# A change to a kernel

A Trainium2 kernel in raw Bass. Each change is traced through the code before it is run; then its result is given, and at the end why.

## The inputs

From the reference program:

~~~python
D_MODEL = 1024
BATCH = 1
SEQ = 2048
DEPTH = 1
DEC_BATCH = 8
DEC_SEQ = 8
PAST_LEN = 8192
PAGE_SIZE = 128
HEAD_DIM = 64
H_A = 8
Q_LORA = 384
KV_LORA = 256
QK_NOPE = 64
QK_ROPE = 32
V_HEAD = 64
H_B = 4
DILATED_PATTERNS = ((128, 1), (512, 4), (2048, 16))
WIN_MAX = 2048
ROT_DIM = HEAD_DIM // 4
H_C = 4
N_MEM = 256
MIX_A = H_A * V_HEAD
MIX_B = H_B * HEAD_DIM
MIX_C = H_C * HEAD_DIM
MIX_WIDTH = MIX_A + MIX_B + MIX_C
ROPE_THETA = 500000.0
EPS = 1e-6
Q_BLOCK = 128
ATT_SCALE = HEAD_DIM ** -0.5
MLA_SCALE = (QK_NOPE + QK_ROPE) ** -0.5
PROJ_SIZES = (Q_LORA, KV_LORA, QK_ROPE, MIX_B, MIX_B, MIX_B, MIX_C, MIX_WIDTH)
D_PROJ = sum(PROJ_SIZES)
SPLIT_POINTS = tuple(int(c) for c in np.cumsum(PROJ_SIZES)[:-1])
kernel_name = 'hymba_mla_dilated_memxattn_decode_step'
_drawn_inputs = setup_inputs
def setup_inputs(seed: int = 0) -> dict:
    key = jax.random.key(seed)
    ks = jax.random.split(key, 21)
    n_pages = PAST_LEN // PAGE_SIZE
    n_used = DEC_BATCH * n_pages
    n_pool = n_used + n_used // 4
    buf_len = min(WIN_MAX, PAST_LEN)
    def normal(k, shape, scale=1.0):
        return jax.random.normal(k, shape, jnp.float32) * scale
    def gain(k, n):
        return 1.0 + normal(k, (DEPTH, n), 0.01)
    page_table = jax.random.permutation(ks[5], n_pool)[:n_used].reshape(DEC_BATCH, n_pages).astype(jnp.int32)
    return {
        'x_prompt': normal(ks[0], (BATCH, SEQ, D_MODEL)),
        'x_sample': normal(ks[1], (DEC_BATCH, DEC_SEQ, D_MODEL)),
        'mem_prompt': normal(ks[2], (BATCH, N_MEM, D_MODEL)),
        'cache_ckv': normal(ks[3], (DEPTH, n_pool, PAGE_SIZE, KV_LORA)),
        'cache_krope': normal(ks[4], (DEPTH, n_pool, PAGE_SIZE, QK_ROPE)),
        'page_table': page_table,
        'cache_win_k': normal(ks[6], (DEPTH, DEC_BATCH, buf_len, H_B, HEAD_DIM)),
        'cache_win_v': normal(ks[7], (DEPTH, DEC_BATCH, buf_len, H_B, HEAD_DIM)),
        'cache_mem_k': normal(ks[8], (DEPTH, DEC_BATCH, N_MEM, H_C, HEAD_DIM)),
        'cache_mem_v': normal(ks[9], (DEPTH, DEC_BATCH, N_MEM, H_C, HEAD_DIM)),
        'norm_in': gain(ks[10], D_MODEL),
        'w_in': normal(ks[11], (DEPTH, D_MODEL, D_PROJ), D_MODEL ** -0.5),
        'q_a_norm': gain(ks[12], Q_LORA),
        'w_uq': normal(ks[13], (DEPTH, Q_LORA, H_A, QK_NOPE + QK_ROPE), Q_LORA ** -0.5),
        'kv_a_norm': gain(ks[14], KV_LORA),
        'w_uk': normal(ks[15], (DEPTH, KV_LORA, H_A, QK_NOPE), KV_LORA ** -0.5),
        'w_uv': normal(ks[16], (DEPTH, KV_LORA, H_A, V_HEAD), KV_LORA ** -0.5),
        'mem_norm': gain(ks[17], D_MODEL),
        'w_mem_kv': normal(ks[18], (DEPTH, D_MODEL, 2 * MIX_C), D_MODEL ** -0.5),
        'w_out': normal(ks[19], (DEPTH, MIX_WIDTH, D_MODEL), MIX_WIDTH ** -0.5),
        'norm_final': 1.0 + normal(ks[20], (D_MODEL,), 0.01),
    }
def setup_inputs(seed=0):
    import zlib
    import numpy as np
    out = dict(_drawn_inputs(seed))
    spreads = {}
    factors = {'cache_ckv': 7.248,
     'cache_krope': 8.0,
     'norm_in': 5.728,
     'q_a_norm': 8.0,
     'kv_a_norm': 5.792,
     'mem_norm': 5.769,
     'norm_final': 5.872}
    for name, (base, spread) in spreads.items():
        noise = np.random.default_rng([zlib.crc32(name.encode()), seed]).standard_normal(out[name].shape)
        drawn = base * np.exp(spread * noise) if base else spread * noise
        out[name] = jnp.asarray(drawn.astype(out[name].dtype))
    for name, factor in factors.items():
        out[name] = (out[name] * factor).astype(out[name].dtype)
    return out
~~~

## The kernel

This version passes the check below. Parts that the changes do not touch are left out, as marked.

~~~python
from contextlib import ExitStack
import numpy as np
import concourse.bass as bass
from concourse import mybir
F32 = mybir.dt.float32
F32R = mybir.dt.float32r
I32 = mybir.dt.int32
ALU = mybir.AluOpType
ACT = mybir.ActivationFunctionType
AXX = mybir.AxisListType.X
P = 128
D = 1024
DK = D // P
SEQ = 2048
NT_PROMPT = SEQ // P
DEC_B, DEC_T = 8, 8
# ... lines 17 to 19 left out
H_A, NOPE, ROPE, VH = 8, 64, 32, 64
QL, KVL = 384, 256
H_B, H_C, HD = 4, 4, 64
# ... lines 23 to 32 left out
CHUNKS = [(0, QL + ROPE), (QL + ROPE, KVL + 256), (QL + ROPE + KVL + 256, 512), (QL + ROPE + KVL + 256 + 512, 256)]
# ... lines 34 to 36 left out
class Buffers:
# ... lines 38 to 40 left out
    def sb(self, name, shape, dt=F32):
        return self.stack.enter_context(self.nc.sbuf_tensor(f"{self.prefix}_{name}", shape, dt, side=self.side))
    def ps(self, name, shape):
        return self.stack.enter_context(self.nc.psum_tensor(f"{self.prefix}_{name}", shape, F32))
    def sem(self, name):
        self.sems.append(self.nc.alloc_semaphore(f"{self.prefix}_{name}"))
# ... lines 47 to 52 left out
    (lh, ll), (rh, rl) = lhs, rhs
    pe.matmul(out, lh, rh, start=start, stop=False)
    pe.matmul(out, lh, rl, start=False, stop=False)
    return pe.matmul(out, ll, rh, start=False, stop=stop)
def input_projection(nc, io, in_rms, mkT, mv):
    RAW = 3
    with ExitStack() as stack:
# ... lines 60 to 70 left out
        rows = b.sb("rows", [P, 2, D])
# ... lines 72 to 78 left out
        kr = b.sb("kr", [P, 2, ROPE])
# ... lines 80 to 112 left out
        def _(sp):
# ... lines 114 to 140 left out
            def store(n, u):
                sp.wait_ge(rope_done, n + 3)
                sp.wait_ge(act_evac, NC * n + 2 * NC)
                t = bass.ds(n * P, P)
                sp.dma_start(io["ckv_out"][t, :], ckv[:, u, :]).then_inc(stored, 16)
                sp.dma_start(io["kr_out"][t, :], kr[:, u, :]).then_inc(stored, 16)
                sp.dma_start(io["wk_out"][t, :].rearrange("t (h d) -> t h d", d=HD), qkb[:, u, H_B:, :]).then_inc(stored, 16)
                sp.dma_start(io["wv_out"][t, :], vb[:, u, :]).then_inc(stored, 16)
                sp.wait_ge(stored, n * 64 + 64)
                sp.sem_inc(staging_free, 1)
# ... lines 151 to 169 left out
        def _(pool):
            def store(n, u):
                t = bass.ds(n * P, P)
                dst = io["featT"].rearrange("(f p) t -> p f t", p=P)
                for g in range(3):
                    pool.wait_ge(tr_evac, n * 3 + g + 3)
                    if g == 1:
                        pool.dma_start(dst[:, 4:7, t], featT[:, g, 0:3, :]).then_inc(featT_stored, 16)
                        pool.dma_start(io["featT"][FB_KR * P:FB_KR * P + ROPE, t], featT[0:ROPE, g, 3, :]).then_inc(featT_stored, 16)
                    else:
                        pool.dma_start(dst[:, 4 * g:4 * g + 4, t], featT[:, g, :, :]).then_inc(featT_stored, 16)
                pool.wait_ge(featT_stored, n * 64 + 64)
                pool.sem_inc(featT_free, 3)
# ... lines 183 to 321 left out
        def _(pe):
            pe.sem_inc(proj_done, 2 * NC)
            def project(n, u, c):
# ... lines 325 to 329 left out
                c0, width = CHUNKS[c]
# ... lines 331 to 356 left out
            def first(c, k):
                c0, width = CHUNKS[c]
# ... lines 359 to 385 left out
class Host:
    CH, CW = 512, 256
# ... lines 388 to 395 left out
        self.qn_raw, self.qr_raw = (self.buf[:, SEQ + 2 * k * self.CW:SEQ + 2 * (k + 1) * self.CW].rearrange("p (u t) -> p u t", u=2) for k in range(2))
        self.first_loaded = b.sem("first_loaded")
class LatentWeights:
    CH = 512
# ... lines 400 to 415 left out
def prompt_windows_and_memory(nc, io, mkT, mv, ahead):
    REC = 256 + 2 * H_B
    NBUF, PART = 4, SEQ // 4
    with ExitStack() as stack:
# ... lines 420 to 430 left out
        bias = b.sb("bias", [P, 2, H_B])
# ... lines 432 to 436 left out
        part = b.sb("part", [P, NBUF, 3, H_B])
# ... lines 438 to 445 left out
        back = b.ps("back", [P, 512])
        consts, loaded, x_first, x_rest = b.sem("consts"), b.sem("loaded"), b.sem("x_first"), b.sem("x_rest")
        staged, scores_done, masked, biased, exp_done = (
# ... lines 449 to 501 left out
        def _(sp):
# ... lines 503 to 510 left out
            def load_ahead(w):
# ... lines 512 to 514 left out
                elif 5 <= w < 5 + SEQ // PART:
                    for dst, f in ((qT, FB_QB), (kT, FB_KB)):
                        part = slice((w - 5) * PART, (w - 4) * PART)
# ... lines 518 to 521 left out
            def slot(w, i, q, s, seg, stages, first):
                if 0 in stages and seg != "mem":
# ... lines 524 to 526 left out
                    for j in range(n):
                        at = 2 - n + j
# ... lines 529 to 563 left out
        def _(pool):
# ... lines 565 to 577 left out
            def split_ahead(step):
# ... lines 579 to 596 left out
                elif step < 6 + 2 * ahead.QK:
                    k, low = divmod(step - 6, 2)
# ... lines 599 to 711 left out
        def _(dve):
# ... lines 713 to 716 left out
            def slot(w, i, q, s, seg, stages, first):
                base = s * NT_PROMPT
                if 0 in stages:
# ... lines 720 to 735 left out
                    dve.tensor_scalar(bias[:, u, :], rec[:, q, 0, 256:256 + H_B], -ATT_SCALE, None, ALU.mult).then_inc(biased, 1)
                    if seg == "d1":
# ... lines 738 to 740 left out
                        dve.tensor_tensor(drop[:, q, :, :], maxima,
                                          top[:].rearrange("p (o h) -> p o h", o=1).broadcast_to([P, 3, H_B]), ALU.subtract).then_inc(dropped, 1)
# ... lines 743 to 756 left out
                if 2 in stages:
# ... lines 758 to 762 left out
                    if seg in ("d16", "d4"):
                        dve.tensor_copy(rec[:, qv, 0, 0:256], back[:, 0:256]).then_inc(result_done, 1)
# ... lines 765 to 777 left out
        rows = H_A * DEC_T
# ... lines 779 to 784 left out
class PromptState:
    CH = 512
    def __init__(self, b):
        self.val = b.sb("val", [P, NT_PROMPT, H_A, VH])
        self.kr_parts = b.sb("kr_parts", [P, SEQ], F32R)
# ... lines 790 to 793 left out
def prompt_latent_projections(nc, io, prompt, sample, ahead, host):
    CH = 512
# ... lines 796 to 804 left out
    Q = H_A * DEC_T
    by_head = lambda ap: ap.rearrange("p s (h t) -> p h s t", t=DEC_T)
    QK, KK = QL // P, KVL // P
    with ExitStack() as stack:
# ... lines 809 to 816 left out
        kr_parts = prompt.kr_parts
# ... lines 818 to 867 left out
        def _(sp):
# ... lines 869 to 880 left out
            for c in range(NCK):
                cols = slice(c * CH, (c + 1) * CH)
# ... lines 883 to 899 left out
                if c == NCK - 1:
# ... lines 901 to 905 left out
                    sp.dma_start(host.qn_raw[:, 0, :], io["mla_qn"][0:P, 0:host.CW]).then_inc(host.first_loaded, 16)
                    sp.dma_start(host.qr_raw[:, 0, :], io["mla_qr"][0:P, 0:host.CW]).then_inc(host.first_loaded, 16)
                sp.dma_start(io["mla_k"].rearrange("(g p) t -> p g t", p=P)[:, :, cols], k_nope[:]).then_inc(k_stored, 16)
# ... lines 909 to 913 left out
                sp.dma_start(io["mla_qn"].rearrange("(g p) t -> p g t", p=P)[:, :, cols], q_nope[:]).then_inc(qn_stored, 16)
        @block.gpsimd
        def _(pool):
# ... lines 917 to 934 left out
            for k in range(2):
                half = slice(k * SEQ // 2, (k + 1) * SEQ // 2)
                pool.tensor_copy(kr_parts[:, half], kr_raw[k]).then_inc(kr_high, 1)
                pool.wait_ge(kr_high, k + 1)
                for n, g in enumerate((1, 3)):
                    rest = slice(ROPE * g, ROPE * g + ROPE)
                    pool.tensor_tensor(kr_parts[rest, half], kr_raw[k][rest, :], kr_parts[rest, half].bitcast(F32), ALU.subtract).then_inc(kr_low, 1)
                    pool.wait_ge(kr_low, 2 * k + n + 1)
        @block.tensor
        def _(pe):
            def side_step(what, k):
# ... lines 946 to 960 left out
                elif what == "score":
                    pe.wait_ge(latent_kept, 2)
                    pe.wait_ge(q_rotated, 4)
                    for s in range(DEC_B):
                        mine = slice(s * DEC_T, (s + 1) * DEC_T)
# ... lines 966 to 1061 left out
        def _(dve):
            def split_ckv(c):
                dve.wait_ge(ckv_high, c + 1)
                dve.tensor_tensor(ckv_lo[:], ckv_raw[:], ckv_hi[:].bitcast(F32), ALU.subtract).then_inc(ckv_low, 1)
            def split_cq(c):
                dve.wait_ge(cq_high, c + 1)
                dve.tensor_tensor(cq_lo[:], cq_raw[:], cq_hi[:].bitcast(F32), ALU.subtract).then_inc(cq_low, 1)
# ... lines 1069 to 1071 left out
            def side_step(what, k):
# ... lines 1073 to 1083 left out
                elif what == "score":
# ... lines 1085 to 1090 left out
                    dve.tensor_tensor(p_new[:], p_new[:], by_new(top_new[:]), ALU.subtract).then_inc(new_link, 1)
                elif what == "turn":
                    dve.wait_ge(new_exp, 1)
                    dve.tensor_reduce(total[0:Q, :], p_new[:], AXX, ALU.add).then_inc(new_summed, 1)
# ... lines 1095 to 1098 left out
            for c in range(NCK):
# ... lines 1100 to 1104 left out
                cols = slice(c * CH, (c + 1) * CH)
                for i in range(PER):
# ... lines 1107 to 1118 left out
                    elif i < OUTS_V + OUTS_K:
# ... lines 1120 to 1122 left out
                    else:
# ... lines 1124 to 1129 left out
                        dve.tensor_tensor(turned_cos[:], src, cos[:, cols], ALU.mult).then_inc(dve_kept, 1)
                        dve.wait_ge(halves_swapped, n + 1)
                        dve.tensor_tensor(turned_sin[:], swapped[:], sin[:, cols], ALU.mult).then_inc(rope_parts, 1)
# ... lines 1133 to 1139 left out
def prompt_latent_attention(nc, io, prompt, sample, host):
    QB = 2
    CW = QB * P
    CH = 512
    NI = SEQ // CW
    UNITS = [(m, i) for m in range(H_A // 2) for i in (range(NI) if m % 2 == 0 else reversed(range(NI)))]
    NU = len(UNITS)
    def key_blocks(i, j):
        return QB * i + j + 1
    def width(u, j, c):
        return min(CH, key_blocks(UNITS[u][1], j) * P - c * CH)
    def chunks(i, j):
        return -(-key_blocks(i, j) * P // CH)
    STEPS_OF_SCORES = [(u, j, c) for u, (m, i) in enumerate(UNITS) for j in range(QB) for c in range(chunks(i, j))]
    SCORES = [(u, j, c, s) for u, j, c in STEPS_OF_SCORES for s in range(2)]
    PAIRS = [i + 1 for m, i in UNITS]
    first_of = {}
    for k, (u, j, c) in enumerate(STEPS_OF_SCORES):
        first_of.setdefault(u, k)
    unit_end = [first_of.get(u + 1, len(STEPS_OF_SCORES)) for u in range(NU)]
    score_at = {entry: n for n, entry in enumerate(SCORES)}
    rows_of_chunks = [(u, j) for u, (m, i) in enumerate(UNITS) for j in range(QB) if chunks(i, j) > 1]
    row_of_chunks = {row: n for n, row in enumerate(rows_of_chunks)}
    def groups(u):
        return -(-PAIRS[u] // 2)
    GROUPS = [(u, list(range(2 * g, min(2 * g + 2, PAIRS[u])))) for u in range(NU) for g in range(groups(u))]
    slots_of = [sum(2 * groups(v) for v in range(u)) for u in range(NU + 1)]
    SCORED_AHEAD = 2
    def scored_by(t):
        for u in range(NU):
            end = slots_of[u] - SCORED_AHEAD
            if t < end:
# ... lines 1172 to 1177 stand in the diff
            nonlocal k
# ... lines 1179 to 1206 stand in the diff
    pair_at = {(u, p): sum(PAIRS[:u]) + p for u in range(NU) for p in range(PAIRS[u])}
    def turns_until(r):
        return sum(what == "turn" for what, u, p in ring[:r])
    def last_turn(u):
        return ring_at["turn", u, PAIRS[u] - 1]
# ... lines 1212 to 1218 stand in the diff
        turned_into = [half[:].rearrange("p (a b) t -> p a b t", a=2)[:, a, :, :] for half in (prompt.q_nope, prompt.k_nope) for a in range(2)]
        RING = len(turned_into)
        outT = b.sb("outT", [P, 2, CW])
        out = b.sb("out", [P, 2, QB, 2, VH])
# ... lines 1223 to 1229 stand in the diff
        inv = b.sb("inv", [P, NR])
        scores = b.ps("scores", [P, 3, CH])
        turned = b.ps("turned", [P, 2, 2, CH])
        outs = b.ps("outs", [P, CH])
        consts, k_loaded, q_loaded0, q_loaded1 = (b.sem(n) for n in ("consts", "k_loaded", "q_loaded0", "q_loaded1"))
        q_loaded = (q_loaded0, q_loaded1)
        q_high, q_ready, k_high, k_ready, padded = (b.sem(n) for n in ("q_high", "q_ready", "k_high", "k_ready", "padded"))
        first_q_high, first_q_ready, first_k_high, first_k_ready = (
            b.sem(n) for n in ("first_q_high", "first_q_ready", "first_k_high", "first_k_ready"))
        scores_done, masked, biased, exp_done = (b.sem(n) for n in ("scores_done", "masked", "biased", "exp_done"))
# ... lines 1240 to 1247 left out
        def _(sp):
            def load_q(u):
                m, i = UNITS[u]
                cols = slice(i * CW, (i + 1) * CW)
                if u == 2:
                    sp.wait_ge(first_q_ready, 2)
                elif u > 2:
                    sp.wait_ge(q_ready, 2 * (u - 2))
                if u == 6:
                    sp.wait_ge(prompt.qn_stored, 16 * SEQ // CH)
                    sp.wait_ge(prompt.qr_last_stored, 64)
                sp.dma_start(qn_raw[:, u % 2, :], io["mla_qn"][m * P:(m + 1) * P, cols]).then_inc(q_loaded[u % 2], 16)
                sp.dma_start(qr_raw[:, u % 2, :], io["mla_qr"][m * P:(m + 1) * P, cols]).then_inc(q_loaded[u % 2], 16)
            def load_first_k(c):
                cols = slice(c * CH, (c + 1) * CH)
                if c == SEQ // CH - 1:
                    sp.wait_ge(prompt.k_stored, 16 * SEQ // CH)
                sp.dma_start(k_raw[:, cols], io["mla_k"][0:P, cols]).then_inc(first_k_loaded[c], 16)
            def load_k(m):
                if m == 1:
                    sp.wait_ge(first_k_ready, 4)
                else:
                    sp.wait_ge(k_ready, 4 * (m - 1))
                sp.dma_start(k_raw[:], io["mla_k"][m * P:(m + 1) * P, :]).then_inc(k_loaded, 16)
            def store(u):
                m, i = UNITS[u]
# ... lines 1274 to 1308 stand in the diff
                    pool.wait_ge(scores_done, 2 * unit_end[NI * (m - 1) - 1])
                cols = slice(c * CH, (c + 1) * CH)
                pool.tensor_copy(k_hi[:, m % 2, cols], k_raw[:, cols]).then_inc(k_high, 1)
                pool.wait_ge(k_high, 4 * (m - 1) + c + 1)
                pool.tensor_tensor(k_lo[:, m % 2, cols], k_raw[:, cols], k_hi[:, m % 2, cols].bitcast(F32), ALU.subtract).then_inc(k_ready, 1)
            pool.wait_ge(padded, 1)
            for u in range(1, NU):
                split_q(u)
                if u % NI in (5, 6) and u // NI + 1 < H_A // 2:
                    for c in (0, 1) if u % NI == 5 else (2, 3):
                        split_k(u // NI + 1, c)
# ... lines 1320 to 1322 left out
            pool.wait_ge(k_ready, 4 * (H_A // 2 - 1))
            pool.indirect_dma_start(host.page, None, ckv_rows, rows).then_inc(host.page_loaded, 16)
            pool.wait_ge(q_ready, 2 * (NU - 1))
            pool.indirect_dma_start(host.page_kr, None, kr_rows, rows).then_inc(host.page_kr_loaded, 16)
        @block.tensor
        def _(pe):
            def score(k):
                u, j, c = STEPS_OF_SCORES[k]
                m, i = UNITS[u]
                if j == 0 and c == 0:
                    if u == 0:
                        pe.wait_ge(first_q_ready, 2)
                    else:
                        pe.wait_ge(q_ready, 2 * u)
                if m == 0:
                    pe.wait_ge(first_k_ready, c + 1)
                elif u % NI == 0:
# ... lines 1340 to 1348 stand in the diff
                        if a == 0 and at >= 3:
                            pe.wait_ge(masked, at - 2)
                        rows = slice(64 * s, 64 * s + 64)
                        mm = pe.matmul(scores[:, at % 3, 0:n], lhs[rows, :], rhs[rows, :], start=a == 0, stop=a == len(parts) - 1)
                        if a == len(parts) - 1:
                            mm.then_inc(scores_done, 1)
            def slot_free(r):
                if r >= 2:
                    pe.wait_ge(turned_act, turns_until(r - 1))
                    pe.wait_ge(turned_dve, r - 1)
            def turn(u, p):
                i = UNITS[u][1]
                r = ring_at["turn", u, p]
                if r == 0:
                    pe.wait_ge(consts, 16)
                pe.wait_ge(exp_done, 2 * QB * (u + 1))
                slot_free(r)
                for kb in range(2):
                    at = 2 * p + kb
                    for w in range(2 * QB):
                        s, j = divmod(w, QB)
                        src = at
                        if at >= key_blocks(i, j):
# ... lines 1372 to 1374 left out
                        for lane in range(2):
                            rows = slice(64 * lane, 64 * lane + 64)
                            mm = pe.transpose(turned[:, r % 2, lane, (kb * 2 * QB + w) * 64:(kb * 2 * QB + w + 1) * 64],
                                              probs[rows, u % 2, w, src * P:(src + 1) * P], ident[rows, rows])
                mm.then_inc(ring_done, 1)
            def value(u, p):
                m, i = UNITS[u]
                g, r = pair_at[u, p], ring_at["turn", u, p]
# ... lines 1383 to 1386 left out
                for kb in range(2):
                    at = 2 * p + kb
                    q0 = max(0, at - QB * i) * P
                    for s in range(2):
                        mm = pe.matmul(outs[64 * s:64 * s + 64, q0:CW], val[:, at, 2 * m + s, :],
                                       turned_into[g % RING][:, kb, s * CW + q0:(s + 1) * CW], start=at == 0, stop=at == 2 * PAIRS[u] - 1)
                mm.then_inc(pv_done, 1)
            def back(u):
                r = ring_at["back", u, 0]
                pe.wait_ge(out_kept, u + 1)
                slot_free(r)
                for j in range(QB):
                    mm = pe.transpose(turned[:, r % 2, 0, j * P:(j + 1) * P], outT[:, u % 2, j * P:(j + 1) * P], ident)
                mm.then_inc(ring_done, 1)
            for what, a, p in STEPS:
                if what == "score":
                    score(a)
                elif what == "turn":
                    turn(a, p)
                elif what == "value":
                    value(a, p)
                else:
                    back(a)
        def kept_lanes(u, p, lane):
            g, r = pair_at[u, p], ring_at["turn", u, p]
            dst = turned_into[g % RING].rearrange("p b (j l) -> p (b j) l", l=P)[:, :, 64 * lane:64 * lane + 64]
            return dst, turned[:, r % 2, lane, :].rearrange("p (m l) -> p m l", l=64)
        @block.scalar
        def _(act):
            def cast_first_k(c):
                cols = slice(c * CH, (c + 1) * CH)
# ... lines 1418 to 1424 stand in the diff
                    act.wait_ge(masked, score_at[u, j, 0, s] + 1)
                row = probs[:, u % 2, w, 0:key_blocks(UNITS[u][1], j) * P]
                act.activation(row, row, ACT.Exp, bias=bias[:, at:at + 1], scale=-1.0, accum_out=total[:, at:at + 1]).then_inc(exp_done, 1)
            def keep_turned(u, p):
                g, r = pair_at[u, p], ring_at["turn", u, p]
                act.wait_ge(ring_done, r + 1)
                if g == 0:
                    act.wait_ge(prompt.qn_stored, 16 * SEQ // CH)
# ... lines 1433 to 1437 left out
                act.activation(dst, src, ACT.Copy).then_inc(turned_act, 1)
            def keep_out(u):
                act.wait_ge(pv_done, pair_at[u, PAIRS[u] - 1] + 1)
                if u >= 2:
                    act.wait_ge(ring_done, ring_at["back", u - 2, 0] + 1)
                act.activation(outT[:, u % 2, :], outs[:, 0:CW], ACT.Copy).then_inc(out_kept, 1)
            act.wait_ge(host.first_loaded, 48)
# ... lines 1445 to 1463 stand in the diff
        def _(dve):
            def split_first_k(c):
                cols = slice(c * CH, (c + 1) * CH)
                dve.wait_ge(first_k_high, c + 1)
                dve.tensor_tensor(k_lo[:, 0, cols], k_raw[:, cols], k_hi[:, 0, cols].bitcast(F32), ALU.subtract).then_inc(first_k_ready, 1)
# ... lines 1469 to 1475 stand in the diff
                last = c == chunks(i, j) - 1
                add = mask[:, CH - wide:] if last else zero[:].broadcast_to([P, CH])
                low = bias[:, at:at + 1] if chunks(i, j) == 1 else lowest[:, at, c:c + 1]
                dve.tensor_tensor_reduce(probs[:, u % 2, w, c * CH:c * CH + wide], scores[:, n % 3, 0:wide], add, -MLA_SCALE, -LOWEST,
                                         ALU.add, ALU.min, low).then_inc(masked, 1)
                if last and c and s:
                    dve.wait_ge(masked, n + 1)
                    dve.tensor_reduce(bias[:, at - 1:at + 1], lowest[:, at - 1:at + 1, 0:c + 1], AXX, ALU.min).then_inc(biased, 1)
            def keep_turned(u, p):
                g, r = pair_at[u, p], ring_at["turn", u, p]
                dve.wait_ge(ring_done, r + 1)
                if g == 0:
                    dve.wait_ge(prompt.qn_stored, 16 * SEQ // CH)
                if g == 2:
                    dve.wait_ge(prompt.k_stored, 16 * SEQ // CH)
                if g >= RING:
                    dve.wait_ge(pv_done, g - RING + 1)
# ... lines 1493 to 1499 stand in the diff
                dve.wait_ge(ring_done, r + 1)
                if u >= 2:
                    dve.wait_ge(stored[u % 2], 16 * (u // 2))
                dve.tensor_tensor(out[:, u % 2, :, :, :].rearrange("p j s d -> p (j s) d"),
                                  turned[:, r % 2, 0, 0:QB * P].rearrange("p (w d) -> p w d", d=VH),
                                  inv[:, rows].rearrange("p (w o) -> p w o", o=1).broadcast_to([P, 2 * QB, VH]), ALU.mult).then_inc(turned_dve, 1)
            dve.wait_ge(padded, 1)
            for n, (hi, lo, raw) in enumerate(((qn_hi, qn_lo, qn_raw), (qr_hi, qr_lo, qr_raw))):
# ... lines 1508 to 1510 left out
                dve.tensor_tensor(lo[:, 0, :], raw[:, 0, :], hi[:, 0, :].bitcast(F32), ALU.subtract).then_inc(first_q_ready, 1)
            dve.wait_ge(masks, 16)
            for what, a, p in STEPS:
                if what == "score":
                    u, j, c = STEPS_OF_SCORES[a]
# ... lines 1516 to 1519 left out
                elif what == "turn":
                    keep_turned(a, p)
                elif what == "back":
# ... lines 1523 to 1533 left out
        self.junk, self.y, self.rows = spare[:, D:], self.raw[0], self.pairs[1]
# ... lines 1535 to 1540 left out
def sample_attention(nc, io, sample, late, host):
    GK = 8 * PAGE
    NG = PAST // GK
    NP = DEC_B * NG
    Q = H_A * DEC_T
    W = H_B * DEC_T
    AHEAD = late.PAGES_AHEAD
# ... lines 1548 to 1569 left out
    M = GK // P
# ... lines 1571 to 1573 left out
    with ExitStack() as stack:
# ... lines 1575 to 1580 left out
        kr = b.sb("kr", [P, AHEAD, M * ROPE])
# ... lines 1582 to 1588 left out
        part = b.sb("part", [P, NP])
        swap = b.sb("swap", [P, P])
        other = b.sb("other", [P, 2, DEC_B])
        low, den, share = (b.sb(n, [P, DEC_B]) for n in ("low", "den", "share"))
# ... lines 1593 to 1622 left out
        scores_done, max_done, biased, exp_done, p_done, pT_dve, pT_act, pv_done, total_done, acc_done = (
            b.sem(n) for n in ("scores_done", "max_done", "biased", "exp_done", "p_done", "pT_dve", "pT_act", "pv_done", "total_done", "acc_done"))
# ... lines 1625 to 1634 left out
        PAST_LINKS, WIN_LINKS = 9, 13
        K_LOADS, V_LOADS = (DEC_T + 2) * 16, (DEC_T + 3) * 16
        @block.sync
        def _(sp):
# ... lines 1639 to 1654 left out
            for s in range(DEC_B):
# ... lines 1656 to 1658 left out
                else:
                    sp.wait_ge(scores_done, item_of["rest", s - 2, 1] + 1)
# ... lines 1661 to 1686 left out
        def _(pool):
# ... lines 1688 to 1697 left out
            for n in range(1, NP):
# ... lines 1699 to 1706 left out
                pool.indirect_dma_start(kr[:, u, :], None, kr_rows, rows).then_inc(kr_loaded[u], 16)
# ... lines 1708 to 1714 left out
            pool.tensor_tensor(late.x_lo[:], late.x, late.x_hi[:].bitcast(F32), ALU.subtract).then_inc(late.x_low, 1)
            pool.wait_ge(mem_scaled, DEC_B)
            for h in range(H_B):
                rows, cols = slice(Q + h * DEC_T, Q + (h + 1) * DEC_T), slice(h * HD, (h + 1) * HD)
                pool.dma_start(mix[:, :, MIX_A + 256 + h * HD:MIX_A + 256 + (h + 1) * HD], acc_win[rows, 1, :, cols]).then_inc(win_stored, 16)
            pool.wait_ge(win_dve, DEC_B)
            for h in range(H_B):
                rows, cols = slice(h * DEC_T, (h + 1) * DEC_T), slice(h * HD, (h + 1) * HD)
                pool.dma_start(mix[:, :, MIX_A + h * HD:MIX_A + (h + 1) * HD], acc_win[rows, 0, :, cols]).then_inc(win_stored, 16)
# ... lines 1724 to 1732 left out
        def _(pe):
# ... lines 1734 to 1751 left out
            def score(n):
# ... lines 1753 to 1758 left out
                if kind == "win":
# ... lines 1760 to 1763 left out
                    mm.then_inc(scores_done, 1)
                    return
                if kind == "rest":
# ... lines 1767 to 1771 left out
                    mm.then_inc(scores_done, 1)
# ... lines 1773 to 1783 left out
                mm.then_inc(scores_done, 1)
# ... lines 1785 to 1812 left out
            def value(n):
# ... lines 1814 to 1825 left out
                values = v_rows[:, s % 2, :, :] if kind == "win" else slots[past_of(n) % AHEAD]
# ... lines 1827 to 1845 left out
            swap_stats(slice(LAST, DEC_B)).then_inc(swapped, 1)
# ... lines 1847 to 1858 left out
        def _(act):
            def keep_keys(n, c):
                act.wait_ge(k_turned, 4 * n + 2 * c + 1)
                if n >= 2:
                    act.wait_ge(scores_done, n - 1)
# ... lines 1864 to 1869 left out
            def exponentials(n):
                kind, s, g = ITEMS[n]
                u = n % 2
                act.wait_ge(biased, n + 1)
                if kind != "past":
                    row = probs[:, u, :, :].rearrange("p j k -> p (j k)")[:, 0:REST if kind == "rest" else 512]
                    act.activation(row, row, ACT.Exp, bias=nb_win[:, g, s:s + 1], scale=ATT_SCALE, accum_out=total_win[:, g, s:s + 1]).then_inc(exp_done, 1)
                    return
                l = past_of(n)
                act.activation(shrink[:, l:l + 1], nb[:, s, g:g + 1], ACT.Exp, bias=nb[:, s, g + 1:g + 2], scale=-1.0)
                if n >= 2:
                    act.wait_ge(p_done, n - 1)
                act.activation(probs[:, u, :, :].rearrange("p j k -> p (j k)"), scores[:, u, :], ACT.Exp, bias=nb[:, s, g + 1:g + 2],
                               scale=MLA_SCALE, accum_out=part[:, l:l + 1]).then_inc(exp_done, 1)
# ... lines 1884 to 1910 left out
        def _(dve):
# ... lines 1912 to 1914 left out
            def keep_keys(n, c):
                dve.wait_ge(k_turned, 4 * n + 2 * c + 2)
                if n >= 2:
                    dve.wait_ge(scores_done, n - 1)
                dve.tensor_copy(lanes_of(n, c, 1), turned_of(n, c, 1)).then_inc(k_dve, 1)
            def turn_rope(n):
# ... lines 1921 to 1924 left out
                if n >= 2:
                    dve.wait_ge(scores_done, past_item[n - 2] + 1)
                dve.transpose(krT[:, n % 2, :], kr[:, n % AHEAD, :] if n else host.page_kr).then_inc(kr_turned, 1)
            def maxima(n):
                kind, s, g = ITEMS[n]
                u = n % 2
                dve.wait_ge(scores_done, n + 1)
                if kind != "past":
# ... lines 1933 to 1938 left out
                    dve.tensor_scalar(nb_win[:, g, s:s + 1], gmax[:, u:u + 1], -ATT_SCALE, None, ALU.mult).then_inc(biased, 1)
# ... lines 1940 to 1973 left out
            def keep_latent(c, some, j):
                cols = slice(some[0] * DEC_T, (some[-1] + 1) * DEC_T)
# ... lines 1976 to 1983 left out
            def past_falls(some, across, k):
# ... lines 1985 to 1987 left out
                at = k * PAST_LINKS
# ... lines 1989 to 1991 left out
            def past_shares(some, across, k):
                at = k * PAST_LINKS
# ... lines 1994 to 2020 left out
            def combine(s):
                mine = acc_win[0:W, 0, s, 0:KVL]
# ... lines 2023 to 2065 left out
def output_projection(nc, io, in_rms, late):
    with ExitStack() as stack:
# ... lines 2068 to 2073 left out
        x_raw, junk, out, rows = late.x, late.junk, late.y, late.rows
# ... lines 2075 to 2093 left out
        W = 2 * DK - 1
# ... lines 2095 to 2188 left out
        def _(dve):
# ... lines 2190 to 2212 left out
            def slot(n, k, u, front=True, ahead=True, back=True, split=True, last=False):
# ... lines 2214 to 2225 left out
                if back:
                    w = 1 - u
                    dve.wait_ge(rows_loaded[w], k * 16 + 16 * u)
                    for c in range(2):
                        dve.wait_ge(y_done, n * 2 + c + 2)
                        part = rows[:, w, c * 512:(c + 1) * 512]
# ... lines 2232 to 2241 left out
        def _(pe):
# ... lines 2243 to 2245 left out
            def gates(n, c):
# ... lines 2247 to 2249 left out
                cols = slice(c * 512, (c + 1) * 512)
# ... lines 2251 to 2253 left out
            def turn(n):
# ... lines 2255 to 2260 left out
            def project(n, u, between=None):
                pe.wait_ge(low_done, n * 2 + 4)
                pe.wait_ge(w_low, W)
                for c in range(2):
# ... lines 2265 to 2267 left out
                    cols = slice(c * 512, (c + 1) * 512)
# ... lines 2269 to 2274 left out
            for k in range(DK):
                if k:
                    pe.wait_ge(w_low, k)
                for c in range(2):
                    cols = slice(c * 512, (c + 1) * 512)
# ... lines 2280 to 2323 left out
def window_multiplicity():
    rows = [16 * (16 * g + p % 16) + p // 16 for g in range(6) for p in range(P)] + list(range(1536, WIN + DEC_T))
    mult = np.zeros((DEC_T, len(rows)), np.float32)
    at = {r: j for j, r in enumerate(rows)}
# ... lines 2328 to 2350 left out
OUTS = {"y_out": (TOK, D), "ckv_out": (TOK, KVL), "kr_out": (TOK, ROPE), "wk_out": (TOK, 256), "wv_out": (TOK, 256),
        "mk_out": (NMEM, 256), "mv_out": (NMEM, 256)}
def kernel(x_prompt, x_sample, mem_prompt, cache_ckv, cache_krope, page_table, cache_win_k, cache_win_v,
# ... lines 2354 to 2391 left out
    y, ckv, kr, wk, wv, mk, mvo = (np.asarray(res[n]) for n in OUTS)
# ... lines 2393 to 2399 left out
~~~

## The check

Each version is built for the chip and then run in the instruction-level simulator with its race detector on. The run must end, and the outputs must be finite and agree with the reference within bounds. A version can fail by a data race, a semaphore race, a deadlock, NaN or inf, wrong values, a read of memory that it has not written, or a refusal by the build. The simulator fills memory that was never written with NaN and refuses most reads of bytes that still belong to an earlier tile. The race detector takes semaphore waits and drains, with what follows from them, as order. Queue order serves between TensorE's matmuls and transposes, except in the row-tile case below; on another engine it does not order a compute instruction's write after an earlier compute instruction's read, whatever the distance. It also counts as data races, when nothing orders them, two engines on one PSUM bank and 32-partition quadrant, reads included; two matmuls from different row tiles of one tiling mode into one bank and quadrant; and two Pool instructions in which different Q7 cores both read or both write the same 16 partitions, the cores being counted from each operand's start partition. A wait on an engine's compute instruction covers its earlier compute instructions. Most reads of SBUF or PSUM bytes last written under another tensor's name are refused, padding included.

## Change 1, to the kernel above

~~~diff
--- before.py
+++ after.py
@@ -1172,6 +1172,7 @@
                 begin = slots_of[u - 1] - SCORED_AHEAD
                 return unit_end[u] - (unit_end[u] - first_of[u]) * (end - t) // (end - begin)
         return len(STEPS_OF_SCORES)
+    PLACES = {2: ("ttbvv", "ttsbvv", "ttsbvvs", "ttsbvsvs", "tstsbvsvs"), 1: ("tbv", "tsbv", "tsbvs", "tssbvs", "tssbvss")}
     def order():
         k = 0
         def scores_until(end):
@@ -1179,28 +1180,27 @@
             while k < end:
                 yield ("score", k, 0)
                 k += 1
-        def values_of(group):
-            u, both = group
-            for a in both:
-                yield ("value", u, a)
         yield from scores_until(scored_by(0))
-        back = None
-        for n, (u, both) in enumerate(GROUPS):
-            for a in both:
-                yield ("turn", u, a)
-            yield from scores_until(scored_by(2 * n + 1))
-            if back is not None:
-                yield ("back", back, 0)
-                back = None
-            if n:
-                yield from values_of(GROUPS[n - 1])
-                if GROUPS[n - 1][0] != u:
-                    back = GROUPS[n - 1][0]
-            yield from scores_until(scored_by(2 * n + 2))
-        if back is not None:
-            yield ("back", back, 0)
-        yield from values_of(GROUPS[-1])
-        yield ("back", NU - 1, 0)
+        backs = []
+        for n in range(len(GROUPS) + 1):
+            turns = [(u, p) for u, both in GROUPS[n:n + 1] for p in both]
+            values = [(u, p) for u, both in GROUPS[n - 1:n] for p in both] if n else []
+            end = min(scored_by(2 * n + 2), len(STEPS_OF_SCORES))
+            for what in PLACES[max(len(turns), len(values))][min(end - k, 4)]:
+                if what == "t" and turns:
+                    yield ("turn", *turns.pop(0))
+                elif what == "s":
+                    yield from scores_until(min(k + 1, end))
+                elif what == "b":
+                    yield from (("back", u, 0) for u in backs)
+                    backs = []
+                elif what == "v" and values:
+                    u, p = values.pop(0)
+                    yield ("value", u, p)
+                    if p == PAIRS[u] - 1:
+                        backs.append(u)
+            yield from scores_until(end)
+        yield from (("back", u, 0) for u in backs)
     STEPS = list(order())
     ring = [(what, u, p) for what, u, p in STEPS if what in ("turn", "back")]
     ring_at = {s: r for r, s in enumerate(ring)}
@@ -1212,7 +1212,8 @@
     with ExitStack() as stack:
         b = Buffers(nc, stack, "mla")
         qn_raw, qr_raw, k_raw = host.qn_raw, host.qr_raw, host.k_raw
-        qn_hi, qn_lo, qr_hi, qr_lo = (b.sb(n, [P, 2, CW], F32R) for n in ("qn_hi", "qn_lo", "qr_hi", "qr_lo"))
+        QBUF = 3
+        qn_hi, qn_lo, qr_hi, qr_lo = (b.sb(n, [P, QBUF, CW], F32R) for n in ("qn_hi", "qn_lo", "qr_hi", "qr_lo"))
         k_hi, k_lo = (b.sb(n, [P, 2, SEQ], F32R) for n in ("k_hi", "k_lo"))
         val, kr_parts = prompt.val, prompt.kr_parts
         probs = b.sb("probs", [P, 2, 2 * QB, SEQ])
@@ -1223,7 +1224,7 @@
         mask = b.sb("mask", [P, CH])
         zero = b.sb("zero", [P, 1])
         ident = host.ident
-        NR = NU * QB * 2
+        NR = 4 * QB * 2
         lowest = b.sb("lowest", [P, NR, SEQ // CH])
         bias = b.sb("bias", [P, NR])
         total = b.sb("total", [P, NR])
@@ -1274,35 +1275,37 @@
                 sp.wait_ge(turned_dve, ring_at["back", u, 0] + 1)
                 rows = io["mix"][i * CW:(i + 1) * CW, m * P:(m + 1) * P].rearrange("(j p) d -> p j d", p=P)
                 sp.dma_start(rows, out[:, u % 2, :, :, :].rearrange("p j s d -> p j (s d)")).then_inc(stored[u % 2], 16)
-            AFTER = 4
             sp.dma_start(mask[:], io["mla_mask"]).then_inc(masks, 16)
             sp.dma_start(ident, io["ident"]).then_inc(consts, 16)
             load_q(1)
             for c in range(1, SEQ // CH):
                 load_first_k(c)
-            for u in range(2, NU):
-                load_q(u)
-                if u % NI == 5 and u // NI + 1 < H_A // 2:
-                    load_k(u // NI + 1)
-                if u >= AFTER:
-                    store(u - AFTER)
-            for u in range(NU - AFTER, NU):
-                store(u)
+            load_q(2)
+            for what, a, p in STEPS:
+                if what == "score" and STEPS_OF_SCORES[a][1:] == (0, 0):
+                    u = STEPS_OF_SCORES[a][0] + 2
+                    if 2 < u < NU:
+                        load_q(u)
+                    if u % NI == 5 and u // NI + 1 < H_A // 2:
+                        load_k(u // NI + 1)
+                elif what == "back":
+                    store(a)
             for s in range(2):
                 sp.wait_ge(stored[s], 16 * (NU // 2))
         @block.gpsimd
         def _(pool):
             pool.memset(zero[:], 0.0).then_inc(padded, 1)
             def split_q(u):
+                v = u % QBUF
                 pool.wait_ge(q_loaded[u % 2], 32 * (u // 2 + u % 2))
-                if u >= 2:
-                    pool.wait_ge(scores_done, 2 * unit_end[u - 2])
-                pool.tensor_copy(qn_hi[:, u % 2, :], qn_raw[:, u % 2, :]).then_inc(q_high, 1)
-                pool.tensor_copy(qr_hi[:, u % 2, :], qr_raw[:, u % 2, :]).then_inc(q_high, 1)
+                if u >= QBUF:
+                    pool.wait_ge(scores_done, 2 * unit_end[u - QBUF])
+                pool.tensor_copy(qn_hi[:, v, :], qn_raw[:, u % 2, :]).then_inc(q_high, 1)
+                pool.tensor_copy(qr_hi[:, v, :], qr_raw[:, u % 2, :]).then_inc(q_high, 1)
                 pool.wait_ge(q_high, 2 * u - 1)
-                pool.tensor_tensor(qn_lo[:, u % 2, :], qn_raw[:, u % 2, :], qn_hi[:, u % 2, :].bitcast(F32), ALU.subtract).then_inc(q_ready, 1)
+                pool.tensor_tensor(qn_lo[:, v, :], qn_raw[:, u % 2, :], qn_hi[:, v, :].bitcast(F32), ALU.subtract).then_inc(q_ready, 1)
                 pool.wait_ge(q_high, 2 * u)
-                pool.tensor_tensor(qr_lo[:, u % 2, :], qr_raw[:, u % 2, :], qr_hi[:, u % 2, :].bitcast(F32), ALU.subtract).then_inc(q_ready, 1)
+                pool.tensor_tensor(qr_lo[:, v, :], qr_raw[:, u % 2, :], qr_hi[:, v, :].bitcast(F32), ALU.subtract).then_inc(q_ready, 1)
             def split_k(m, c):
                 pool.wait_ge(k_loaded, 16 * m)
                 if m >= 2:
@@ -1340,9 +1343,9 @@
                     pe.wait_ge(k_ready, 4 * (m - 1) + c + 1)
                 n = width(u, j, c)
                 mine, cols = slice(j * P, (j + 1) * P), slice(c * CH, c * CH + n)
-                parts = ((qn_hi[:, u % 2, mine], k_hi[:, m % 2, cols]), (qr_hi[:, u % 2, mine], kr_parts[:, cols]),
-                         (qn_hi[:, u % 2, mine], k_lo[:, m % 2, cols]), (qn_lo[:, u % 2, mine], k_hi[:, m % 2, cols]),
-                         (qr_lo[:, u % 2, mine], kr_parts[:, cols]))
+                nh, nl, rh, rl = (part[:, u % QBUF, mine] for part in (qn_hi, qn_lo, qr_hi, qr_lo))
+                kh, kl, kr = k_hi[:, m % 2, cols], k_lo[:, m % 2, cols], kr_parts[:, cols]
+                parts = ((nh, kh), (rh, kr), (nh, kl), (nl, kh), (rl, kr))
                 for a, (lhs, rhs) in enumerate(parts):
                     for s in range(2):
                         at = 2 * k + s
@@ -1418,7 +1421,7 @@
                 act.wait_ge(first_k_loaded[c], 16 if c else 48)
                 act.activation(k_hi[:, 0, cols], k_raw[:, cols], ACT.Copy).then_inc(first_k_high, 1)
             def exponentials(u, j, s):
-                at, w = (u * QB + j) * 2 + s, s * QB + j
+                at, w = ((u * QB + j) * 2 + s) % NR, s * QB + j
                 if (u, j) in row_of_chunks:
                     act.wait_ge(biased, row_of_chunks[u, j] + 1)
                 else:
@@ -1445,19 +1448,22 @@
             act.activation(qn_hi[:, 0, :], qn_raw[:, 0, :], ACT.Copy).then_inc(first_q_high, 1)
             cast_first_k(0)
             act.activation(qr_hi[:, 0, :], qr_raw[:, 0, :], ACT.Copy).then_inc(first_q_high, 1)
+            waiting = []
             for what, a, p in STEPS:
                 if what == "score":
                     u, j, c = STEPS_OF_SCORES[a]
                     if j == 0 and c == 0 and u in CHUNK_BEHIND:
                         cast_first_k(CHUNK_BEHIND[u])
-                    for s in range(2):
-                        if c == 0 and (u or j):
-                            exponentials(*((u, j - 1, s) if j else (u - 1, QB - 1, s)))
-                    if a == len(STEPS_OF_SCORES) - 1:
-                        for s in range(2):
-                            exponentials(u, j, s)
+                    if waiting:
+                        exponentials(*waiting.pop(0))
+                    if c == chunks(UNITS[u][1], j) - 1:
+                        waiting.extend([(u, j, 0), (u, j, 1)])
                 elif what == "turn":
+                    while waiting and waiting[0][0] <= a:
+                        exponentials(*waiting.pop(0))
                     keep_turned(a, p)
+                    if waiting:
+                        exponentials(*waiting.pop(0))
                 elif what == "value" and p == PAIRS[a] - 1:
                     keep_out(a)
         @block.vector
@@ -1469,7 +1475,7 @@
             def keep_scores(n):
                 u, j, c, s = SCORES[n]
                 i = UNITS[u][1]
-                at, w, wide = (u * QB + j) * 2 + s, s * QB + j, width(u, j, c)
+                at, w, wide = ((u * QB + j) * 2 + s) % NR, s * QB + j, width(u, j, c)
                 if j == 0 and c == 0 and s == 0 and u >= 2:
                     dve.wait_ge(ring_done, last_turn(u - 2) + 1)
                 dve.wait_ge(scores_done, n + 1)
@@ -1493,7 +1499,7 @@
                 dst, src = kept_lanes(u, p, 1)
                 dve.tensor_copy(dst, src).then_inc(turned_dve, 1)
             def finish(u):
-                r, rows = ring_at["back", u, 0], slice(2 * QB * u, 2 * QB * (u + 1))
+                r, rows = ring_at["back", u, 0], slice(2 * QB * u % NR, 2 * QB * u % NR + 2 * QB)
                 dve.wait_ge(exp_done, 2 * QB * (u + 1))
                 dve.reciprocal(inv[:, rows], total[:, rows]).then_inc(inverted, 1)
                 dve.wait_ge(inverted, u + 1)
~~~

### Trace

1. The hunks in order.
 - `PLACES` and the new `order()`: alter the sequence of score, turn, value and back steps, which every engine follows.
 - `QBUF = 3`: the four split-query tiles grow from 2 to 3 slots.
 - `NR = 4 * QB * 2`: `lowest`, `bias`, `total` and `inv` shrink from 128 columns to 16.
 - SP: loads and stores now follow STEPS; `AFTER` goes.
 - `split_q` and `score`: query slots taken modulo QBUF.
 - `exponentials` and `keep_scores`: `at` is taken modulo NR.
 - Scalar loop: exponentials go through a `waiting` list.
 - `finish`: `rows` is taken modulo NR.

2. Constants. CW = 256, NI = 8, NU = 32, NR = 16. Units 0 to 7 have i rising, 8 to 15 falling, 16 to 23 rising, 24 to 31 falling. PAIRS is i + 1 and a group holds two pairs. Units 13 to 18 have i = 2, 1, 0, 0, 1, 2, with 2, 1, 1, 1, 1, 2 groups. Columns of unit u start at 4u % 16, so units u and u + 4 share them.

3. Does the third query slot stay safe? `split_q(u)` waits `scores_done, 2 * unit_end[u - QBUF]`, which covers the last matmul reading slot u % 3. Unit 0 is written into slot 0, units 1 and 2 into fresh slots, and unit 3 waits for unit 0's scores. PE's `q_ready, 2 * u` covers the pool writes. The raw slots remain u % 2, with `load_q(u)` waiting `q_ready, 2 * (u - 2)`. Growth is 4 tiles × 1 KiB = 4096 bytes per partition, while four statistics tiles shrink from 128 to 16 columns: `lowest` alone gives back 112 × 4 × 4 = 1792 bytes, and the other three 448 each, together 3136. Net growth is 960 bytes. The total cannot be formed from the printed lines.

4. Can the SP order block? `load_q(u + 2)` is issued at the first score of u, and `load_q(2)` before the loop, so unit 3's queries come at unit 1. `load_k(1)` comes at unit 3's first score and waits `first_k_ready, 4`, holding back store(0) for a time. `finish(2)` needs that store. Its back step falls in group 5, where unit 5's first score precedes the b. Where chunk 3 is cast depends on `CHUNK_BEHIND`, which is left out. A cast at or before unit 5 clears this wait; no cycle is shown.

5. Are the `bias` and `lowest` rings safe? `keep_scores` for unit u waits `ring_done, last_turn(u - 2) + 1`. That turn on PE waited `exp_done, 2 * QB * (u - 1)`, so all exponentials of unit u - 4 have read their bias. The `lowest` readers are on the same vector engine, before `biased`, which act had waited on. Closed.

6. Is `total` safe? Act writes it through `accum_out=total[:, at:at + 1]`. The vector engine reads it in `dve.reciprocal(inv[:, rows], total[:, rows])` within `finish(u)`. With 128 columns no column had a second writer. Now exponentials of u + 4 must come after finish(u)'s reciprocal. The waits in `exponentials` are `biased` or `masked` for its own row, so they help only if finish(u) precedes that row's keep_scores on the vector queue.

7. The valley at units 14 to 17. Let G be the group of unit 16. `scored_by` puts unit 16's two score steps in group G - 2 (unit 14's), unit 17's two in G - 1, and unit 18's four in G. The orders are:
 - G - 2, "ttsbvvs": turn 14p0, turn 14p1, score 16j0, value 13p2, score 16j1. The last value appends 13 to `backs`, after the b.
 - G - 1, "ttsbvvs": turn 15p0, score 17j0, back 13, value 14p0, value 14p1, score 17j1.
 - G, "tssbvss": turn 16p0, score 18, score 18, back 14, value 15p0, score 18, score 18.
So the vector engine handles score 17j0 before finish(13), and 17 and 13 share columns 4 to 7.

8. When does act run unit 17's first exponential? Following `waiting`: turn 15p0 pops 16j0s1; score 17j0 pops 16j1s0 and appends 17j0; score 17j1 pops 16j1s1. At turn 16p0, nothing is flushed, since 17 > 16. `keep_turned(16, 0)` runs, then 17j0s0 is popped. It writes total column (17*2+0)*2 % 16 = 4. finish(13) reads columns 4 to 7.

9. Does anything order the two? The exponential waits `masked, score_at[17, 0, 0, 0] + 1`; unit 17 row 0 has 3 key blocks, one chunk, so it is not in `row_of_chunks`. That increment precedes finish(13). Next, `keep_turned(16, 0)` waits `ring_done` for turn 16. PE there waits `exp_done` 68 and `slot_free(r)`. The ring before it reads turn 15 (r - 2), back 13 (r - 1). `turned_dve, r - 1` covers items 0 to r - 2, hence turn 15 and not back 13. PE's score 17j1 waits `masked` only up to 17j0s0. `keep_out(14)` waits `pv_done` and the back of 12, both PE; PE's back 13 waits `out_kept`, an act signal.

10. The omitted lines of `value` and `keep_turned` lie before the point reached. Value 14 needs its own turned tiles, which precede back 13, and act's tail can need only PE frees by the pattern of the vector copy. No printed wait reaches the reciprocal of unit 13. The exponential's wait reaches keep_scores 17j0s0, and the reciprocal is a later instruction on that queue. An act write after a vector read is thus unordered. The Trainium skill's overview says the engines run in parallel and synchronise only through semaphores.

11. Is it repeated? finish(14) follows unit 18's first two score steps, whose `biased` also precedes that reciprocal, so the same gap threatens column 8 onwards. At the start, back 0 falls in group 2 and unit 4's scores begin in group 3, so that end is ordered.

12. Weighing. The query slots and the bias ring close; SP blocking is not shown. The `total` ring leaves finish(13)'s read and 17j0s0's write with no chain between them, independently of input values. Forecast: the race detector reports a data race on `total` in SBUF.

Verdict before the run: it fails with a data race (chance of passing: 8 in 100).

### Result

The version failed with a data race.

~~~text
RaceCondition: Single-core race (core 0)
WRITE(mla_total) without proper synchronization with prior op READ(mla_total) which is DVE instruction #1841, but this WRITE is only synchronized with DVE instructions through #1838.
Prior Instruction I-13433 : DVE Reciprocal wait:S[mla_exp_done]>=56 out=[dt.float32@mla_inv_set+4:[[16, 128], [1, 4]]] in=[dt.float32@mla_total_set+4:[[16, 128], [1, 4]]]  update:S[mla_inverted]++1
Current Instruction I-12347 : ACT Activation wait:S[mla_masked]>=165 out=[dt.float32@mla_probs_set+8192:[[16384, 128], [1, 384]], dt.float32@mla_total_set+4:[[16, 128], [1, 1]]] in=[dt.float32@mla_probs_set+8192:[[16384, 128], [1, 384]], dt.float32@mla_bias_set+4:[[16, 128], [1, 1]], -1, 0] func=ActivationFunctionType.Exp  update:S[mla_exp_done]++1
~~~

## Trying a fix

Steps 7 to 9 found it: DVE #1841 is finish(13)'s reciprocal on `total` columns 4 to 7. Act's write at column 4 waits `masked` 165, synchronised only through #1838. A repair must make act wait for `inverted` from unit u - 4, which also closes step 11's units.

~~~diff
--- before.py
+++ after.py
@@ -1423,4 +1423,6 @@
             def exponentials(u, j, s):
                 at, w = ((u * QB + j) * 2 + s) % NR, s * QB + j
+                if u >= 4 and j == 0 and s == 0:
+                    act.wait_ge(inverted, u - 3)
                 if (u, j) in row_of_chunks:
                     act.wait_ge(biased, row_of_chunks[u, j] + 1)
~~~

`inverted` reaches u - 3 once the reciprocal of unit u - 4 is done, so no column of `total` is rewritten early, and no space is added. The new risk is deadlock. At the tight units 17, 18 and 19, backs 13, 14 and 15 stand in STEPS before act's first exponential, so finish needs only earlier steps. SP's store of unit 0 behind load_k(1) needs chunk 3, whose cast at or before unit 5 clears that wait, as in step 4. Left-out lines and a hidden race remain the doubt. Chance of passing: 85 in 100.

The patched version passed the check.

The run confirms the wait for build and simulator; the patched version was not run on a chip. It cures the fault: act's write now follows the reciprocal. Given up is the overlap of a unit's first exponential with that reciprocal four units back. Units 14 and 18 are mended too, though no run tested them alone. "A repair must make act wait for `inverted`" is too strong: a longer `total` ring could also do.

## Why change 1 failed

The deciding rule is the check's: the race detector takes semaphore waits and drains, with what follows from them, as order between engines, and a wait on an engine's compute instruction covers, of that engine's compute instructions, only that one and earlier ones. Before the change, `NR = NU * QB * 2` protected these lines. The Trainium skill's overview also calls unsynchronised concurrent access a real hazard: a chip could scale unit 13's output by the reciprocal of unit 17's sum.

The trace in hindsight. The forecast was right, by the real cause, and steps 7 to 9 decided it. Recounted, groups 38, 39 and 40 give the orders in step 7, and the `waiting` list gives step 8's pops. The 3136 and 960 bytes of step 3 also hold. Step 1 is too wide in "which every engine follows": Pool walks the units in `for u in range(1, NU):`, not STEPS.

Step 4 rested on the unprinted `CHUNK_BEHIND`, and step 10 on omitted lines and "by the pattern of the vector copy". The passing run, with the same SP order and the same tile sizes, settles the blocking and space doubts for build and simulator. Step 11's second pair, units 14 and 18, was not reported; in the patched version unit 18 waits for `inverted` to reach 15, which is unit 14's reciprocal.

To carry over. When per-unit columns become a ring, find each column's last reader and check that a chain of waits, through other engines if need be, leads from that reader or, if it is a compute instruction, from a later compute instruction on its queue to the next writer. Steps that move can break such a chain. Test it first where units are shortest, and for each tile separately: `bias` was safe at a length that failed for `total`.
